# A change to a kernel

A Trainium2 kernel in Tile. Each change is traced through the code before it is run; then its result is given, and at the end why.

## The inputs

From the reference program:

~~~python
D_MODEL = 1024
BATCH = 1
SEQ = 512
DEPTH = 2
DEC_BATCH = 8
DEC_SEQ = 8
PAST_LEN = 1024
PAGE_SIZE = 128
N_EVEN = (DEPTH + 1) // 2
N_ODD = DEPTH // 2
A_WIDTH = D_MODEL // 2
CHUNK = 128
A_GROUPS = 4
A_GROUP_DIM = A_WIDTH // A_GROUPS
B_HEADS = 4
B_QK_DIM = 64
B_V_DIM = 2 * B_QK_DIM
B_WIDTH = B_HEADS * B_V_DIM
IN_EVEN_WIDTH = 2 * A_WIDTH + 2 * B_HEADS * 2 * B_QK_DIM + B_WIDTH
Q_BLOCK = 128
SCALE = B_QK_DIM ** -0.5
SSM_GROUP = 16
SSM_GROUPS = D_MODEL // SSM_GROUP
SSM_STATE = 64
D_FF = ((8 * D_MODEL // 3 + 255) // 256) * 256
EPS = 1e-6
kernel_name = 'hybrid_sgu_diffattn_s5_step'
_first_inputs = setup_inputs
_narrow_inputs = setup_inputs
~~~

The reference program's inputs, by name, type and shape:

~~~text
x_prompt: float32 [1, 512, 1024]
x_sample: float32 [8, 8, 1024]
cache_k: float32 [1, 80, 128, 4, 128]
cache_v: float32 [1, 80, 128, 4, 128]
page_table: int32 [8, 8]
state_ssm_re: float32 [1, 8, 64, 64]
state_ssm_im: float32 [1, 8, 64, 64]
norm_mix: float32 [2, 1024]
norm_ffn: float32 [2, 1024]
norm_final: float32 [1024]
w_in_even: float32 [1, 1024, 2560]
w_out_even: float32 [1, 1024, 1024]
sgu_norm: float32 [1, 512]
sgu_w: float32 [1, 4, 128, 128]
sgu_b: float32 [1, 4, 128]
lambda_q1: float32 [1, 64]
lambda_k1: float32 [1, 64]
lambda_q2: float32 [1, 64]
lambda_k2: float32 [1, 64]
attn_subln: float32 [1, 128]
ssm_a_re: float32 [1, 64, 64]
ssm_a_im: float32 [1, 64, 64]
ssm_log_dt: float32 [1, 64]
ssm_b_re: float32 [1, 64, 64, 16]
ssm_b_im: float32 [1, 64, 64, 16]
ssm_c_re: float32 [1, 64, 16, 64]
ssm_c_im: float32 [1, 64, 16, 64]
ssm_d: float32 [1, 1024]
w_glu: float32 [1, 1024, 2048]
b_glu: float32 [1, 2048]
w_ffn_in: float32 [2, 1024, 5632]
w_ffn_out: float32 [2, 2816, 1024]
~~~

## The kernel

This version passes the check below. Parts that the changes do not touch are left out, as marked.

~~~python
import math
from contextlib import ExitStack
import concourse.bass as bass
import concourse.tile as tile
from concourse import mybir
from concourse._compat import with_exitstack
from concourse.masks import make_identity
F32 = mybir.dt.float32
F32R = mybir.dt.float32r
I32 = mybir.dt.int32
AF = mybir.ActivationFunctionType
ALU = mybir.AluOpType
AX = mybir.AxisListType
P = 128
NT = 576
NP = 512
HF = 288
DM = 1024
KD = 8
FF = 2816
NF = 22
EPS = 1e-6
NB = 8
NCH = 72
NR, NA, NPG, NWR = 42, 19, 6, 2
FPARTS = ((0, 6), (6, 6), (12, 6), (18, 4))
class Driver:
    def __init__(self):
        self.sides = []
    def add(self, gen, pace):
        s = [gen, pace, 0.0]
        self.sides.append(s)
        return s
    def tick(self, amount=1.0):
        for s in list(self.sides):
            s[2] += s[1] * amount
            while s[2] >= 1.0 and s in self.sides:
                s[2] -= 1.0
                self.step(s)
    def step(self, s):
        try:
            next(s[0])
        except StopIteration:
            self.sides.remove(s)
    def drain(self, *which):
        todo = [s for s in self.sides if not which or s in which]
        while any(s in self.sides for s in todo):
            for s in todo:
                if s in self.sides:
                    self.step(s)
@with_exitstack
def kernel_body(ctx, tc, I, O, stop=None, dbg=None):
    nc = tc.nc
    V, A, G, PE, SP = nc.vector, nc.scalar, nc.gpsimd, nc.tensor, nc.sync
    cp = ctx.enter_context(tc.tile_pool(name="cp", bufs=1))
    wr = ctx.enter_context(tc.tile_pool(name="wr", bufs=NWR))
    wh = ctx.enter_context(tc.tile_pool(name="wh", bufs=2))
    ring = ctx.enter_context(tc.tile_pool(name="ring", bufs=NR))
    ap = ctx.enter_context(tc.tile_pool(name="ap", bufs=NA))
    pg = ctx.enter_context(tc.tile_pool(name="pg", bufs=NPG))
    sm = ctx.enter_context(tc.tile_pool(name="sm", bufs=6))
    rp = ctx.enter_context(tc.tile_pool(name="rp", bufs=1))
    pm = ctx.enter_context(tc.tile_pool(name="pm", bufs=3, space=bass.MemoryType.PSUM))
    ps = ctx.enter_context(tc.tile_pool(name="ps", bufs=5, space=bass.MemoryType.PSUM))
    dp = ctx.enter_context(tc.tile_pool(name="dp", bufs=1, space=bass.MemoryType.DRAM))
    cnt = [0]
    def nm(s):
        cnt[0] += 1
        return f"{s}_{cnt[0]}"
    def blk(name, shape=(P, NT), dt=F32):
        return ring.tile(list(shape), dt, tag="ring", name=nm(name))
    def ablk(name, shape=(P, NT), dt=F32):
        return ap.tile(list(shape), dt, tag="ap", name=nm(name))
    def small(name, n, dt=F32):
        return sm.tile([P, n], dt, tag=f"sm{n}", name=nm(name))
    def bank(name, shape=(P, 512)):
        return ps.tile(list(shape), F32, tag="bank", name=nm(name))
    def mbank(name):
        return pm.tile([P, 512], F32, tag="mm", name=nm(name))
    def const(name, shape, dt=F32):
        return cp.tile(list(shape), dt, tag=name, name=name)
    def half(t, hf):
        return t[:, HF * hf:HF * hf + HF]
    def h2(t):
        return t.rearrange("p (h c) -> p h c", h=2)
    def f32(t):
        return t.bitcast(F32)
    drv = Driver()
    ident = const("ident", [P, P])
    make_identity(nc, ident)
# ... lines 91 to 98 left out
    NV = r0
# ... lines 100 to 106 left out
    for hf in range(2):
        for i in range(5):
            n = P if i < 4 else 64
            src = I["x_prompt"][0, P * i:P * i + P] if i < 4 else I["x_sample"].rearrange("b t d -> (b t) d")
            xt[i][hf] = blk("xt", (P, 512))
            SP.dma_start(out=xt[i][hf][0:n], in_=src[:, 512 * hf:512 * hf + 512])
    def rsqrt(v, n, parts=P):
        ii = small("rsi", n, I32)[0:parts]
        V.tensor_scalar(ii, v.bitcast(I32), 1, None, op0=ALU.logical_shift_right)
# ... lines 116 to 125 left out
    def rstd_from(ssq, n, dim, parts=P):
        v = small("var", n)[0:parts]
        V.tensor_scalar(v, ssq, 1.0 / dim, EPS, op0=ALU.mult, op1=ALU.add)
        return rsqrt(v, n, parts)
    def bcast_rows(rstd):
        pb = [bank("rbp"), bank("rbq")]
        rb = rp.tile([P, NT], F32, tag="rb", name=nm("rb"))
        for i in range(5):
# ... lines 134 to 136 left out
            c = P * (i % 4)
            PE.matmul(pb[i // 4][:, c:c + n], lhsT=ones[0:n, :], rhs=dg[0:n, 0:n], start=True, stop=True)
            if i == 1:
                A.copy(rb[:, 0:256], pb[0][:, 0:256])
        A.copy(rb[:, 256:512], pb[0][:, 256:512])
        A.copy(rb[:, 512:NT], pb[1][:, 0:64])
        return rb
    def split(src, scale=None):
        hi = blk("hi", dt=F32R)
        lo = blk("lo", dt=F32R)
        if scale is None:
            A.copy(hi, src)
            V.tensor_tensor(lo, src, f32(hi), op=ALU.subtract)
        else:
            A.activation(hi, src, AF.Copy, scale=scale)
            V.scalar_tensor_tensor(lo, src, scale, f32(hi), op0=ALU.mult, op1=ALU.subtract)
        return hi, lo
    units = []
    def unit(pairs, nk, body, key=None):
        units.append(dict(w=pairs, nk=nk, body=body))
    def raw_load(u):
        t = wr.tile([P, 8, 256], F32, tag="raw", name=nm("raw"))
        o = 0
        for ap, k0, c0, n in u["load"]:
            nk = u["lnk"]
            SP.dma_start(out=t[:, 0:nk, o:o + n],
                         in_=ap[P * k0:P * (k0 + nk), c0:c0 + n].rearrange("(k p) c -> p k c", p=P))
            o += n
        u["raw"] = t
        return t
    def wsplit(raw, nk, o, lo_eng=None):
        hi = wh.tile([P, 8, P], F32R, tag="wh", name=nm("wh"))
        lo = wh.tile([P, 8, P], F32R, tag="wl", name=nm("wl"))
        src = raw[:, 0:nk, o:o + P]
        A.copy(hi[:, 0:nk], src)
        (lo_eng or V).tensor_tensor(lo[:, 0:nk], src, f32(hi[:, 0:nk]), op=ALU.subtract)
        return hi, lo
    def unit_mm(hl, xs, nk, evac, kmajor):
        hi, lo = hl
        pts = {}
        def mm(k, hf):
            if k == 0:
                pts[hf] = mbank("acc")
            xh, xl = xs[k]
            for wi, (w, x) in enumerate(((hi, xh), (hi, xl), (lo, xh))):
                PE.matmul(pts[hf][:, 0:HF], lhsT=w[:, k, :], rhs=half(x, hf),
                          start=(k == 0 and wi == 0), stop=(k == nk - 1 and wi == 2))
# ... lines 184 to 187 left out
                if k % 2 == 1:
                    yield
            for hf in range(2):
                evac(hf, pts[hf][:, 0:HF])
        else:
            for hf in range(2):
                for k in range(nk):
                    mm(k, hf)
                    if k == nk // 2:
                        yield
                yield
                evac(hf, pts[hf][:, 0:HF])
    class Stream:
        def __init__(self):
            self.q = []
            self.nl = 0
            self.nsp = 0
            self.done = 0
        def push(self, parts, nk, xs, evac, kmajor=False):
            ld = dict(load=parts, lnk=nk)
            for j in range(2):
                self.q.append(dict(ld=ld, j=j, nk=nk, xs=xs, evac=evac[j], km=kmajor and j == 0))
        def prefetch(self):
            while self.nl < len(self.q) and self.nl < self.done + 2 * NWR:
                u = self.q[self.nl]
                if u["j"] == 0:
                    raw_load(u["ld"])
                self.nl += 1
            while self.nsp < len(self.q) and self.nsp < self.done + 2:
                u = self.q[self.nsp]
                u["hl"] = wsplit(u["ld"]["raw"], u["nk"], P * u["j"], G if self.nsp < 2 else None)
                self.nsp += 1
        def run(self, upto):
            while self.done < upto:
                self.prefetch()
                u = self.q[self.done]
                for _ in unit_mm(u["hl"], u["xs"], u["nk"], u["evac"], u["km"]):
                    drv.tick()
                self.done += 1
    W = Stream()
    w_in = I["w_in_even"][0]
    gx = [None] * KD
    qT = [None] * 4
    kT = [None] * 4
    vbT = [None] * 4
    vT = [None] * 4
    uT = [None] * 4
    def ev_scaled(dst, i):
        def f(hf, pt):
            if hf == 0:
                dst[i] = blk("proj")
            V.tensor_tensor(half(dst[i], hf), pt, half(st0.need(), hf), op=ALU.mult)
        return f
    def push_in(dst, c0, j):
        W.push([(w_in, 0, c0 + 256 * j, 256)], KD, gx, [ev_scaled(dst, 2 * j), ev_scaled(dst, 2 * j + 1)],
               kmajor=(dst is qT and j == 0))
    for j in range(2):
        push_in(qT, 1024, j)
        push_in(kT, 1536, j)
        push_in(vbT, 2048, j)
    for dst, c0 in ((vT, 512), (uT, 0)):
        for j in range(2):
            push_in(dst, c0, j)
    W.prefetch()
    dX = [dp.tile([P, NT], F32, name=f"dX{k}") for k in range(KD)]
    ssq0 = small("ssq0", 10)
    V.memset(ssq0, 0.0)
    for hf in range(2):
        for i in range(5):
            n = P if i < 4 else 64
            junk = blk("junk", (P, 512))
            A.activation(junk[0:n], xt[i][hf][0:n], AF.Square, accum_out=ssq0[0:n, 2 * i + hf:2 * i + hf + 1])
    for k in range(KD):
        hf, c = k // 4, (k % 4) * P
        pa, pb = (bank("xT"), bank("xU")) if k % 2 == 0 else (mbank("xT"), bank("xU"))
        for i in range(4):
            PE.transpose(pa[:, P * i:P * i + P], xt[i][hf][:, c:c + P], ident)
        PE.transpose(pb[:, 0:64], xt[4][hf][0:64, c:c + P], ident[0:64, 0:64])
        hi = blk("gxh", dt=F32R)
        lo = blk("gxl", dt=F32R)
        x0 = blk("x")
        gk = g_mix0[:, k:k + 1]
        for pt, cs in ((pa, slice(0, NP)), (pb[:, 0:64], slice(NP, NT))):
            A.activation(hi[:, cs], pt, AF.Copy, scale=gk)
            V.scalar_tensor_tensor(lo[:, cs], pt, gk, f32(hi[:, cs]), op0=ALU.mult, op1=ALU.subtract)
            V.tensor_copy(x0[:, cs], pt)
        A.dma_start(out=dX[k], in_=x0)
        gx[k] = (hi, lo)
    class Stat0:
        rb = None
        def steps(self):
            yield
            s5 = small("s5", 5)
            V.tensor_reduce(s5, ssq0.rearrange("p (i h) -> p i h", h=2), axis=AX.X, op=ALU.add)
            r = rstd_from(s5, 5, DM)
            yield
            yield
            self.rb = bcast_rows(r)
        def start(self):
            self.gen = drv.add(self.steps(), 1.0)
        def need(self):
            if self.rb is None:
                drv.drain(self.gen)
            return self.rb
    st0 = Stat0()
    st0.start()
    def rows_out(srcT, h, po, smp):
        tp = bank("rows")
        for i in range(4):
            PE.transpose(tp[:, P * i:P * i + P], srcT[h][:, P * i:P * i + P], ident)
        tq = bank("rowt")
        PE.transpose(tq[0:64, 0:P], srcT[h][:, NP:NT], ident)
        t = blk("rows", (P, 4, P))
        A.copy(t, tp.rearrange("p (i d) -> p i d", i=4))
        V.tensor_copy(smp[:, h, :], tq[0:64, 0:P])
        SP.dma_start(out=po[0, 0].rearrange("(i p) h d -> h p i d", p=P)[h], in_=t)
        return t
    Vh = [None] * 4
    kn = ablk("kn", (P, 4, 64))
    Vs = ablk("Vs", (64, 4, P))
    ks = ablk("ks", (64, 4, P))
    def krows(h):
        V.tensor_copy(kn[:, h, :], kT[h][:, NP:NT])
        rows_out(kT, h, O[2], ks)
        if h == 3:
            SP.dma_start(out=O[4][0].rearrange("b t h d -> (b t) h d"), in_=ks)
    def vrows(h):
        Vh[h] = rows_out(vbT, h, O[3], Vs)
        if h == 3:
            SP.dma_start(out=O[5][0].rearrange("b t h d -> (b t) h d"), in_=Vs)
    sgn_b = blk("sgn_b", (P, 512))
    A.dma_start(out=sgn_b, in_=I["sgu_norm"][0:1].partition_broadcast(P).rearrange("p o d -> p (o d)"))
    sb_b = blk("sb_b", (P, 4, P))
    A.dma_start(out=sb_b, in_=I["sgu_b"][0:1].partition_broadcast(P).rearrange("p o g t -> p (o g) t"))
    sub_b = const("sub_b", [P, P])
    A.dma_start(out=sub_b, in_=I["attn_subln"][0:1].partition_broadcast(P).rearrange("p o d -> p (o d)"))
    lamt = blk("lamt", (P, 256))
    for n, key in enumerate(("lambda_q1", "lambda_k1", "lambda_q2", "lambda_k2")):
        A.dma_start(out=lamt[:, 64 * n:64 * n + 64], in_=I[key][0:1].partition_broadcast(P).rearrange("p o d -> p (o d)"))
    sgw = blk("sgw", (P, 4, P))
    A.dma_start(out=sgw, in_=I["sgu_w"][0].rearrange("g t s -> t g s"))
    ptt = blk("ptt", (P, 64, 2), I32)
    A.dma_start(out=ptt, in_=I["page_table"].rearrange("a b -> (a b)").bitcast(I32)
                .rearrange("(n two) -> n two", two=2).partition_broadcast(P))
    LAM0 = 0.8 - 0.6 * math.exp(-0.3 * 0)
    lamp = small("lamp", P)
    V.tensor_tensor(lamp.rearrange("p (a c) -> p a c", a=2), lamt.rearrange("p (a b c) -> p a b c", a=2, b=2)[:, :, 0, :],
                    lamt.rearrange("p (a b c) -> p a b c", a=2, b=2)[:, :, 1, :], op=ALU.mult)
    lams = const("lams", [P, 4])
    V.tensor_reduce(lams[:, 0:2], lamp.rearrange("p (a c) -> p a c", a=2), axis=AX.X, op=ALU.add)
    A.activation(lams[:, 0:2], lams[:, 0:2], AF.Exp)
    V.scalar_tensor_tensor(lams[:, 2:3], lams[:, 0:1], LAM0, lams[:, 1:2], op0=ALU.add, op1=ALU.subtract)
    V.tensor_scalar(lams[:, 3:4], lams[:, 2:3], -1.0, None, op0=ALU.mult)
    neglam = lams[:, 3:4]
    V.tensor_scalar(sub_b, sub_b, 1.0 - LAM0, None, op0=ALU.mult)
    cmask = const("cmask", [P, P])
    G.memset(cmask, 0.0)
    G.affine_select(out=cmask, in_=cmask, compare_op=ALU.is_ge, fill=-1e30, base=0, pattern=[[-1, P]], channel_multiplier=1)
    wps = bank("wps")
    for g in range(4):
        PE.transpose(wps[:, P * g:P * g + P], sgw[:, g, :], ident)
    WT = blk("WT", (P, 4, P))
    A.copy(WT, wps.rearrange("p (g t) -> p g t", g=4))
    G.affine_select(out=WT, in_=WT, compare_op=ALU.is_ge, fill=0.0, base=0, pattern=[[0, 4], [1, P]], channel_multiplier=-1)
    ri = const("ri", [P, 8], I32)
    G.iota(ri[:, 0:1], pattern=[[0, 1]], base=0, channel_multiplier=1)
    V.tensor_scalar(ri[:, 1:2], ri[:, 0:1], 7, None, op0=ALU.bitwise_and)
    V.tensor_scalar(ri[:, 2:3], ri[:, 0:1], 4, 1, op0=ALU.logical_shift_right, op1=ALU.bitwise_and)
    V.tensor_scalar(ri[:, 3:4], ri[:, 0:1], 3, 1, op0=ALU.logical_shift_right, op1=ALU.bitwise_and)
    V.tensor_scalar(ri[:, 4:5], ri[:, 0:1], 5, None, op0=ALU.logical_shift_right)
    rf = const("rf", [P, 8])
    V.tensor_copy(rf[:, 0:5], ri[:, 0:5])
    V.scalar_tensor_tensor(rf[:, 5:6], rf[:, 2:3], 8.0, rf[:, 1:2], op0=ALU.mult, op1=ALU.add)
    V.scalar_tensor_tensor(rf[:, 5:6], rf[:, 4:5], 16.0, rf[:, 5:6], op0=ALU.mult, op1=ALU.add)
    V.tensor_scalar(rf[:, 6:7], neglam, 1.0, None, op0=ALU.subtract)
    V.tensor_tensor(rf[:, 6:7], rf[:, 6:7], rf[:, 3:4], op=ALU.mult)
    V.tensor_scalar(rf[:, 6:7], rf[:, 6:7], 1.0, None, op0=ALU.add)
    sgn = rf[:, 6:7]
    coli = blk("coli", (P, P), I32)
    G.iota(coli, pattern=[[1, P]], base=0, channel_multiplier=0)
    colf = blk("colf", (P, P))
    V.tensor_copy(colf, coli)
    csel = const("csel", [P, 64])
    V.tensor_scalar(csel, colf[:, 0:64], rf[:, 5:6], None, op0=ALU.is_equal)
    maskw = const("maskw", [P, 14, 8])
    mtmp = small("mtmp", P, I32)
# ... lines 374 to 401 left out
    bps = bank("bps")
    PE.matmul(bps[0:64, 0:256], lhsT=r8.rearrange("p a b -> p (a b)"), rhs=w8.rearrange("p g a b -> p (g a b)"), start=True, stop=True)
    BD = blk("BD", (64, 4, 64))
    V.tensor_tensor(BD, bps[0:64, 0:256].rearrange("p (g c) -> p g c", g=4),
                    bmask.rearrange("p a b -> p (a b)").unsqueeze(1).to_broadcast([64, 4, 64]), op=ALU.mult)
    oT = [None] * 4
    ao = [None] * 8
    def prompt_attn(heads):
        def probs(h, i):
            n = P * (i + 1)
            es = []
            sums = small("sums", 2)
            for e in range(2):
                sp = bank("S")
                PE.matmul(sp[:, 0:n], lhsT=qT[h][64 * e:64 * e + 64, P * i:P * i + P],
                          rhs=kT[h][64 * e:64 * e + 64, 0:n], start=True, stop=True)
                V.tensor_tensor(sp[:, n - P:n], sp[:, n - P:n], cmask, op=ALU.add)
                m = small("m", 1)
# ... lines 420 to 439 left out
        def values(h, i, at, o):
            op = bank("O")
            for j in range(i + 1):
                PE.matmul(op[:, 0:P], lhsT=at[:, P * j:P * j + P], rhs=Vh[h][:, j, :],
                          start=(j == 0), stop=(j == i))
            V.tensor_copy(o[:, P * i:P * i + P], op[:, 0:P])
        def normed(h, o):
            sq = blk("osq", (P, 512))
            G.tensor_tensor(sq, o, o, op=ALU.mult)
            ss = small("oss", 4)
            V.tensor_reduce(ss, sq.rearrange("p (i d) -> p i d", i=4), axis=AX.X, op=ALU.add)
            r = rstd_from(ss, 4, P)
            o4 = o.rearrange("p (i d) -> p i d", i=4)
            V.tensor_tensor(o4, o4, sub_b.unsqueeze(1).to_broadcast([P, 4, P]), op=ALU.mult)
            V.tensor_tensor(o4, o4, r.unsqueeze(2).to_broadcast([P, 4, P]), op=ALU.mult)
        def out(h, o):
            tp = bank("oTp")
            for i in range(4):
                PE.transpose(tp[:, P * i:P * i + P], o[:, P * i:P * i + P], ident)
            oT[h] = blk("oT")
            A.copy(oT[h][:, 0:NP], tp)
        todo = [(h, i) for h in heads for i in range(4)]
        pr, at, o = {}, {}, {}
# ... lines 463 to 474 left out
                if i == 3:
                    normed(h, o[h])
                yield
            if 0 <= t - 4 < len(todo) and todo[t - 4][1] == 3:
                h = todo[t - 4][0]
                out(h, o.pop(h))
                yield
    def sample_attn():
        Qz = [ablk("Qz", (P, 2, NB, 32)) for _ in range(2)]
        for t in Qz:
            G.memset(t, 0.0)
        for h in range(4):
            for e in range(2):
                for par in range(2):
                    dst = Qz[h // 2][64 * e:64 * e + 64, h % 2, :, 16 * par + 8 * e:16 * par + 8 * e + 8]
                    dst = dst.rearrange("p (bp two) q -> p bp two q", two=2)[:, :, par, :]
                    src = qT[h][64 * e:64 * e + 64, NP:NT].rearrange("p (bp two q) -> p bp two q", two=2, q=8)[:, :, par, :]
                    V.tensor_copy(dst, src)
        OS = [ablk("OS", (P, 4, P)) for _ in range(2)]
        atn = ablk("atn", (64, 4, 80))
        G.memset(atn, 0.0)
        ckr = I["cache_k"][0].rearrange("n t h d -> (n t) (h d)")
        cvr = I["cache_v"][0].rearrange("n t h d -> (n t) (h d)")
        def gather(src, b, j, name):
            t = pg.tile([P, 512], F32, tag="pg", name=nm(name))
            G.indirect_dma_start(out=t, out_offset=None, in_=src,
                                 in_offset=bass.IndirectOffsetOnAxis(ap=pidx[:, 8 * b + j:8 * b + j + 1], axis=0))
            return t
        for bp in range(4):
            S = []
            mx = small("mx", 3)
            for c in range(2):
                sp = bank("ssc")
                for b2 in range(2):
                    b = 2 * bp + b2
                    pages = [gather(ckr, b, 4 * c + j, "kpg") for j in range(4)]
                    KT = []
                    for h in range(4):
                        tp = bank("ktp")
                        for j in range(4):
                            PE.transpose(tp[:, P * j:P * j + P], pages[j][:, P * h:P * h + P], ident)
                        kt = ablk("kt", (P, 512))
                        if h % 2 == 0:
                            A.copy(kt, tp)
                        else:
                            V.tensor_copy(kt, tp)
                        KT.append(kt)
                        yield
                    for h in range(4):
                        PE.matmul(sp[32 * h:32 * h + 32, :], lhsT=Qz[h // 2][:, h % 2, b, :], rhs=KT[h],
                                  start=(b2 == 0), stop=(b2 == 1), tile_position=(0, 32 * h))
                    yield
                V.reduce_max(mx[:, c:c + 1], sp, axis=AX.X)
                s = ablk("S", (P, 512))
                A.copy(s, sp)
                S.append(s)
            sp = bank("ssn")
            for b2 in range(2):
                for h in range(4):
                    PE.matmul(sp[32 * h:32 * h + 32, 0:64], lhsT=Qz[h // 2][:, h % 2, 2 * bp + b2, :], rhs=kn[:, h, :],
                              start=(b2 == 0), stop=(b2 == 1), tile_position=(0, 32 * h))
            sn = small("sn", 64)
            V.tensor_tensor(sn, sp[:, 0:64], maskw[:, 6 - 2 * bp:14 - 2 * bp, :].rearrange("p a b -> p (a b)"), op=ALU.add)
            V.reduce_max(mx[:, 2:3], sn, axis=AX.X)
            nmx = small("nmx", 1)
            V.reduce_max(nmx, mx, axis=AX.X)
            V.tensor_scalar(nmx, nmx, -0.125, None, op0=ALU.mult)
            sums = small("ssum", 3)
            for c in range(2):
                A.activation(S[c], S[c], AF.Exp, bias=nmx, scale=0.125, accum_out=sums[:, c:c + 1])
            A.activation(sn, sn, AF.Exp, bias=nmx, scale=0.125, accum_out=sums[:, 2:3])
            yield
            st = small("st", 1)
            V.tensor_reduce(st, sums, axis=AX.X, op=ALU.add)
            rc = small("src", 1)
            V.reciprocal(rc, st)
            V.tensor_tensor(rc, rc, sgn, op=ALU.mult)
            C = small("C", 64)
            V.tensor_scalar(C, csel, rc, None, op0=ALU.mult)
            yield
            tp = bank("satp")
            for c in range(8):
                PE.matmul(tp[:, 64 * c:64 * c + 64], lhsT=S[c // 4][:, P * (c % 4):P * (c % 4) + P], rhs=C, start=True, stop=True)
                if c == 3:
                    yield
            at = ablk("sat")
            G.memset(at[:, 512:528], 0.0)
            A.copy(at[:, 0:512], tp)
            tp = bank("satn")
            PE.matmul(tp[0:64, 0:64], lhsT=sn, rhs=C, start=True, stop=True)
            V.tensor_copy(atn[:, bp, 0:64], tp[0:64, 0:64])
            yield
            for b2 in range(2):
                b = 2 * bp + b2
                ob = bank("so")
                for j in range(8):
                    vp = gather(cvr, b, j, "vpg")
                    for h in range(4):
                        PE.matmul(ob[32 * h:32 * h + 32, 0:P], lhsT=at[:, 64 * j + 16 * h:64 * j + 16 * h + 32],
                                  rhs=vp[:, P * h:P * h + P], start=(j == 0), stop=(j == 7), tile_position=(0, 32 * h))
                    if j % 2 == 1:
                        yield
                A.copy(OS[b // 4][:, b % 4, :], ob[:, 0:P])
                yield
        for n in range(2):
            ob = bank("son")
            for j in range(4):
                b = 4 * n + j
                for h in range(4):
                    PE.matmul(ob[32 * h:32 * h + 32, P * j:P * j + P], lhsT=atn[:, b // 2, 16 * h:16 * h + 32],
                              rhs=Vs[:, h, :], start=True, stop=True, tile_position=(0, 32 * h))
            V.tensor_tensor(OS[n].rearrange("p a b -> p (a b)"), OS[n].rearrange("p a b -> p (a b)"), ob, op=ALU.add)
            yield
        for o in OS:
            sq = ablk("osq", (P, 4, P))
            G.tensor_tensor(sq, o, o, op=ALU.mult)
            ss = small("oss", 4)
            V.tensor_reduce(ss, sq, axis=AX.X, op=ALU.add)
            r = rstd_from(ss, 4, P)
            G.tensor_tensor(o, o, sub_b.unsqueeze(1).to_broadcast([P, 4, P]), op=ALU.mult)
            V.tensor_tensor(o, o, r.unsqueeze(2).to_broadcast([P, 4, P]), op=ALU.mult)
            yield
        while oT[3] is None:
            yield
        for n, o in enumerate(OS):
            tp = bank("soT")
            for j in range(4):
                PE.transpose(tp[:, P * j:P * j + P], o[:, j, :], ident)
            for h in range(4):
                for b2 in range(2):
                    src = tp.rearrange("p (bp two c) -> p bp two c", bp=2, two=2)[:, :, b2, 32 * h + 8 * b2:32 * h + 8 * b2 + 8]
                    dst = oT[h][:, NP + 32 * n:NP + 32 * n + 32].rearrange("p (bp two q) -> p bp two q", bp=2, two=2)[:, :, b2, :]
                    V.tensor_copy(dst, src)
            yield
    vn = []
    def v_norm():
        gv = vT
        for f in range(4):
            A.activation(gv[f], vT[f], AF.Gelu_apprx_tanh)
        ss = small("vss", 5)
        V.memset(ss, 0.0)
        for i in range(5):
            n = P if i < 4 else 64
            tp = bank("vtm")
            for f in range(4):
                PE.transpose(tp[0:n, P * f:P * f + P], gv[f][:, P * i:P * i + n], ident)
            t = blk("vn", (P, 512))
            V.tensor_copy(t[0:n], tp[0:n])
            junk = blk("junk", (P, 512))
            A.activation(junk[0:n], tp[0:n], AF.Square, accum_out=ss[0:n, i:i + 1])
            vn.append(t)
            yield
        r = rstd_from(ss, 5, 512)
        for i in range(5):
            n = P if i < 4 else 64
            V.scalar_tensor_tensor(vn[i][0:n], vn[i][0:n], r[0:n, i:i + 1], sgn_b[0:n], op0=ALU.mult, op1=ALU.mult)
            yield
        SP.dma_start(out=O[6][0].rearrange("b t d -> (b t) d"), in_=vn[4][0:64])
    def sgu():
        for g in range(4):
            u = uT[g]
            A.activation(u, u, AF.Gelu_apprx_tanh)
            pa, pb = bank("sg"), bank("sh")
            for i in range(4):
                PE.matmul(pa[:, P * i:P * i + P], lhsT=vn[i][:, P * g:P * g + P], rhs=WT[:, g, :], start=True, stop=True)
            PE.matmul(pb[:, 0:64], lhsT=vn[4][0:64, P * g:P * g + P], rhs=BD[:, g, :], start=True, stop=True)
            t = blk("sgt")
            V.tensor_tensor(t[:, 0:NP].rearrange("p (n t) -> p n t", n=4), pa.rearrange("p (n t) -> p n t", n=4),
                            sb_b[:, g, :].unsqueeze(1).to_broadcast([P, 4, P]), op=ALU.add)
            V.tensor_tensor(t[:, NP:NT].rearrange("p (n t) -> p n t", n=8), pb[:, 0:64].rearrange("p (n t) -> p n t", n=8),
                            sb_b[:, g, 0:8].unsqueeze(1).to_broadcast([P, 8, 8]), op=ALU.add)
            V.tensor_tensor(t, t, u, op=ALU.mult)
            ao[g] = split(t)
            yield
    def nat_view(t):
        return t.rearrange("p (h n t) -> p h n t", h=2, t=8)
    class Stat:
        def __init__(self):
            self.acc = rp.tile([P, 640], F32, tag="acc", name=nm("acc"))
            G.memset(self.acc[:, NT:640], 0.0)
            self.n = 0
            self.rb = None
            self.gen = None
        def add(self, x):
            if self.n == 0:
                A.activation(self.acc[:, 0:NT], x, AF.Square)
            else:
                q = blk("sq")
                A.activation(q, x, AF.Square)
                G.tensor_tensor(self.acc[:, 0:NT], self.acc[:, 0:NT], q, op=ALU.add)
            self.n += 1
        def tm(self):
            pb = bank("ssq")
            for i in range(5):
                PE.matmul(pb[:, i:i + 1], lhsT=self.acc[:, P * i:P * i + P], rhs=ones[:, 0:1], start=True, stop=True)
            return rstd_from(pb[:, 0:5], 5, DM)
        def steps(self):
            yield
            r = self.tm()
            yield
            yield
            self.rb = bcast_rows(r)
        def start(self):
            self.gen = drv.add(self.steps(), 1.0)
        def need(self):
            if self.rb is None:
                drv.drain(self.gen)
            return self.rb
    w_out = I["w_out_even"][0]
    xa = [None] * KD
    x1 = [None] * KD
    gx1 = [None] * KD
    st1 = Stat()
    def newx():
        return blk("x")
    def ev_a(m):
        def f(hf, pt):
            V.tensor_tensor(half(xa[m], hf), pt, half(xa[m], hf), op=ALU.add)
        return f
    def ev_o(m):
        def f(hf, pt):
            if hf == 0:
                x1[m] = newx()
            V.tensor_tensor(x1[m].rearrange("p (t h n) -> p h n t", t=8, h=2)[:, hf],
                            pt.rearrange("p (n t) -> p n t", t=8), nat_view(xa[m])[:, hf], op=ALU.add)
            if hf == 0:
                return
            gx1[m] = split(x1[m], g_ffn0[:, m:m + 1])
            st1.add(x1[m])
        return f
    xs_a, xs_o = [None] * 4, [None] * 4
    for mp in range(4):
        W.push([(w_out, 0, 256 * mp, 256)], 4, xs_a, [ev_a(2 * mp), ev_a(2 * mp + 1)])
    for mp in range(4):
        W.push([(w_out, 4, 256 * mp, 256)], 4, xs_o, [ev_o(2 * mp), ev_o(2 * mp + 1)])
    def side(gen, pace):
        return drv.add(gen, pace)
    W.run(6)
    for h in (0, 1):
        vrows(h)
    pat = side(prompt_attn((0, 1)), 1.3)
    for h in (0, 1):
        krows(h)
    W.run(12)
    for h in (2, 3):
        vrows(h)
        krows(h)
    samp = side(sample_attn(), 2.3)
    drv.drain(pat)
    pat = side(prompt_attn((2, 3)), 0.9)
    W.run(16)
    vno = side(v_norm(), 0.5)
    W.run(20)
    drv.drain(pat, vno)
    sg = side(sgu(), 1.0)
    drv.drain(sg)
    xs_a[:] = ao[0:4]
    for m in range(KD):
        xa[m] = blk("xa")
        tc.keep_in_program_order(SP.dma_start(out=xa[m], in_=dX[m]))
        if m % 2 == 1:
            W.run(20 + m + 1)
    drv.drain()
    for h in range(4):
        ao[4 + h] = split(oT[h])
    xs_o[:] = ao[4:8]
    if dbg and stop == "p2":
        for j in range(8):
            dbg(f"aoh{j}", ao[j][0])
            dbg(f"aol{j}", ao[j][1])
    if stop == "p2":
        return
    W.run(36)
    if stop == "p3":
        for j in range(8):
            dbg(f"x{j}", x1[j])
        return
    def push_ffn(l, gx, stat, xin, ev_last):
        wi, wo = I["w_ffn_in"][l], I["w_ffn_out"][l]
        cur = list(xin)
        nxt = {}
        for pi, (f0, nf) in enumerate(FPARTS):
            hs = [None] * nf
            sg = {}
            def ev_gate(f, sg=sg):
                def fn(hf, pt):
                    if hf == 0:
                        sg[f] = blk("tg")
                    t = sg[f]
                    V.tensor_tensor(half(t, hf), pt, half(stat.need(), hf), op=ALU.mult)
                    if hf == 1:
                        A.activation(t, t, AF.Silu)
                return fn
            def ev_up(f, hs=hs, sg=sg):
                def fn(hf, pt):
                    if hf == 0:
                        hs[f] = blk("tu")
                    t = hs[f]
                    V.tensor_tensor(half(t, hf), pt, half(stat.need(), hf), op=ALU.mult)
                    if hf == 1:
                        V.tensor_tensor(t, t, sg.pop(f), op=ALU.mult)
                        hs[f] = split(t)
                return fn
            def ev_mid(m):
                def fn(hf, pt):
                    if hf == 0:
                        nxt[m] = newx()
                    V.tensor_tensor(half(nxt[m], hf), pt, half(cur[m], hf), op=ALU.add)
                    if hf == 1:
                        cur[m] = nxt[m]
                return fn
            def ev_fin(m):
                def fn(hf, pt):
                    ev_last(m, hf, pt, cur[m])
                return fn
# ... lines 790 to 794 left out
    dG = [dp.tile([P, 8, P], F32, name=f"dG{k}") for k in range(KD)]
    dF = [dp.tile([P, 8, P], F32, name=f"dF{k}") for k in range(KD)]
    dZ = [dp.tile([8, 16, 240], F32, name=f"dZ{k}") for k in range(KD)]
    dL = [dp.tile([P, 8, P], F32, name=f"dL{k}") for k in range(KD)]
    dT = [dp.tile([P, 2, 512], F32, name=f"dT{k}") for k in range(4)]
    pp8 = const("pp8", [P, 3, 32])
    x2i = const("x2i", [P, NB, 64])
    MAGIC = 12582912.0
    def rnd(dst, src, scale):
        V.tensor_scalar(dst, src, scale, MAGIC, op0=ALU.mult, op1=ALU.add)
        V.tensor_scalar(dst, dst, MAGIC, None, op0=ALU.subtract)
    def expf(dst, src):
        n = 64
        xb = ablk("exb", (P, 9, 64))
        xi = iter(range(9))
        def small(name, n, dt=F32):
            t = xb[:, next(xi), :]
            return t if dt == F32 else t.bitcast(dt)
# ... lines 813 to 823 left out
        V.tensor_scalar(p, p, 1.0, None, op0=ALU.add)
        qi = small("eqi", n, I32)
        V.tensor_scalar(qi, q, 127.0, None, op0=ALU.add)
        V.tensor_scalar(qi, qi, 23, None, op0=ALU.logical_shift_left)
        V.tensor_tensor(dst, p, qi.bitcast(F32), op=ALU.mult)
    def sincos(sd, cd, th):
        n = 64
        xb = [ablk("scb", (P, 9, 64)) for _ in range(2)]
        xi = iter(range(18))
        def small(name, n, dt=F32):
            i = next(xi)
            return xb[i // 9][:, i % 9, :]
# ... lines 836 to 848 left out
        V.tensor_tensor(sn, sn, m, op=ALU.mult)
# ... lines 850 to 852 left out
        V.tensor_tensor(z, r, r, op=ALU.mult)
        t = small("stt", n)
        V.tensor_scalar(t, z, -1.9515295891e-4, 8.3321608736e-3, op0=ALU.mult, op1=ALU.add)
        V.tensor_tensor(t, t, z, op=ALU.mult)
        V.scalar_tensor_tensor(t, t, -1.6666654611e-1, z, op0=ALU.add, op1=ALU.mult)
        si = small("ssi", n)
        V.scalar_tensor_tensor(si, t, 1.0, r, op0=ALU.add, op1=ALU.mult)
        u = small("suu", n)
        V.tensor_scalar(u, z, 2.443315711809948e-5, -1.388731625493765e-3, op0=ALU.mult, op1=ALU.add)
        V.tensor_tensor(u, u, z, op=ALU.mult)
# ... lines 863 to 865 left out
        V.tensor_scalar(ci, u, 1.0, None, op0=ALU.add)
        w = small("sww", n)
        V.tensor_tensor(sd, si, cn, op=ALU.mult)
        V.tensor_tensor(w, ci, sn, op=ALU.mult)
        V.tensor_tensor(sd, sd, w, op=ALU.add)
        w2 = small("sw2", n)
        V.tensor_tensor(cd, ci, cn, op=ALU.mult)
        V.tensor_tensor(w2, si, sn, op=ALU.mult)
        V.tensor_tensor(cd, cd, w2, op=ALU.subtract)
    def cmul(E, dr, di, ar, ai, br, bi, tmp, conj=False):
        E.tensor_tensor(tmp[0], ar, br, op=ALU.mult)
        E.tensor_tensor(tmp[1], ai, bi, op=ALU.mult)
        E.tensor_tensor(tmp[2], ar, bi, op=ALU.mult)
        E.tensor_tensor(tmp[3], ai, br, op=ALU.mult)
        E.tensor_tensor(dr, tmp[0], tmp[1], op=ALU.subtract)
        E.tensor_tensor(di, tmp[2], tmp[3], op=ALU.add)
    def pp_view(t):
        return t.rearrange("p (k par pr) -> p k par pr", k=8, par=2)
    def s5_prep():
# ... lines 885 to 902 left out
        L = ablk("L", (P, 8, 64))
# ... lines 904 to 906 left out
        V.tensor_tensor(th, aim, dt, op=ALU.mult)
        V.tensor_tensor(t0, are, dt, op=ALU.mult)
# ... lines 909 to 913 left out
        PU = [ablk("PU", (P, 9, 64)) for _ in range(2)]
# ... lines 915 to 927 left out
        V.tensor_tensor(t0, are, are, op=ALU.mult)
        V.tensor_tensor(t1, aim, aim, op=ALU.mult)
        V.tensor_tensor(t0, t0, t1, op=ALU.add)
        V.reciprocal(t1, t0)
        V.tensor_scalar(t2, PU[0][:, 1, :], 1.0, None, op0=ALU.subtract)
        V.tensor_tensor(t0, t2, are, op=ALU.mult)
        V.tensor_tensor(t3, PU[1][:, 1, :], aim, op=ALU.mult)
        V.tensor_tensor(t0, t0, t3, op=ALU.add)
        V.tensor_tensor(fr, t0, t1, op=ALU.mult)
        V.tensor_tensor(t0, PU[1][:, 1, :], are, op=ALU.mult)
        V.tensor_tensor(t3, t2, aim, op=ALU.mult)
        V.tensor_tensor(t0, t0, t3, op=ALU.subtract)
        V.tensor_tensor(fi, t0, t1, op=ALU.mult)
        V.tensor_tensor(e8, er, er, op=ALU.mult)
        V.tensor_tensor(e8, e8, e8, op=ALU.mult)
        V.tensor_tensor(e8, e8, e8, op=ALU.mult)
# ... lines 944 to 950 left out
        for par in range(2):
            rows = slice(64 * par, 64 * par + 64)
            for dst, src in ((pp8[:, 0, :], e8), (pp8[:, 1, :], PU[0][:, 8, :]), (pp8[:, 2, :], PU[1][:, 8, :]),
                             (ph[:, 0, :], cs), (ph[:, 1, :], sn)):
                V.tensor_copy(dst[rows].rearrange("p (k pr) -> p k pr", k=8), pp_view(src)[rows, :, par, :])
        wpt = ablk("wp", (P, 2, 6, 32))
        wp = [wpt[:, c] for c in range(2)]
        m0, m1, m2 = (t0[:, 0:32], t1[:, 0:32], t2[:, 0:32])
        def unit_len(i):
            V.tensor_tensor(m0, wp[0][:, i, :], wp[0][:, i, :], op=ALU.mult)
            V.tensor_tensor(m1, wp[1][:, i, :], wp[1][:, i, :], op=ALU.mult)
            V.tensor_tensor(m0, m0, m1, op=ALU.add)
            V.tensor_scalar(m0, m0, -0.5, 1.5, op0=ALU.mult, op1=ALU.add)
            for c in range(2):
                V.tensor_tensor(wp[c][:, i, :], wp[c][:, i, :], m0, op=ALU.mult)
# ... lines 966 to 976 left out
        for kk in range(4):
# ... lines 978 to 986 left out
            for c in range(2):
                SP.dma_start(out=dT[kk][:, c, :], in_=tb[c].rearrange("p a n -> p (a n)"))
        def load_bc(hf):
            br = ablk("braw", (P, 32, 16))
            for c, key in enumerate(("ssm_b_re", "ssm_b_im")):
                SP.dma_start(out=br[64 * c:64 * c + 64], in_=I[key][0, 32 * hf:32 * hf + 32].rearrange("g p c -> p g c"))
            cs_ = ablk("cst", (P, 4, P))
            for c, key in enumerate(("ssm_c_re", "ssm_c_im")):
                SP.dma_start(out=cs_[:, :, 64 * c:64 * c + 64],
                             in_=I[key][0, 32 * hf:32 * hf + 32].rearrange("(k g) c p -> (g c) k p", k=4))
            return br, cs_
# ... lines 998 to 1011 left out
        V.tensor_tensor(dq3, dq3, eye16.unsqueeze(1).to_broadcast([P, 16, 16]), op=ALU.mult)
        for k in range(KD):
# ... lines 1014 to 1040 left out
            for hh in range(2):
                gs = slice(g0 + 4 * hh, g0 + 4 * hh + 4)
                js = slice(4 * hh, 4 * hh + 4)
                def outer(E1, E2, nd, X, Y, PWr, PWi, name):
                    f = ablk(name, (P, 4, nd, 16))
                    t = ablk("ft", (P, 4, nd, 16))
                    sh = [P, 4, nd, 16]
                    E1.tensor_tensor(f, X[:, js, :].unsqueeze(2).to_broadcast(sh),
                                     PWr[:, 0:nd, gs].rearrange("p d g -> p g d").unsqueeze(3).to_broadcast(sh), op=ALU.mult)
                    E2.tensor_tensor(t, Y[:, js, :].unsqueeze(2).to_broadcast(sh),
                                     PWi[:, 0:nd, gs].rearrange("p d g -> p g d").unsqueeze(3).to_broadcast(sh), op=ALU.mult)
                    V.tensor_tensor(f, f, t, op=ALU.add)
                    return f
                f = outer(V, G, 9, Cx, Cy, PU[0], PU[1], "Fn")
                SP.dma_start(out=dF[k][:, js, :], in_=f[:, :, 1:9, :].rearrange("p g d c -> p g (d c)"))
                gn = outer(V, G, 8, Bx, By, PU[0], PU[1], "Gn")
                yield
                for q in range(4):
                    j = 4 * hh + q
                    PE.matmul(kp[32 * q:32 * q + 32, hh, :], lhsT=Bx[:, j:j + 2, :].rearrange("p g c -> p (g c)"),
                              rhs=f[:, q, 0:8, :].rearrange("p d c -> p (d c)"), start=True, stop=True, tile_position=(0, 32 * q))
                tp = bank("gT")
                for q in range(4):
                    PE.transpose(tp[:, P * q:P * q + P], gn[:, q, :, :].rearrange("p d c -> p (d c)"), ident)
                gt = ablk("gt", (P, 4, P))
                A.copy(gt, tp.rearrange("p (g c) -> p g c", g=4))
                SP.dma_start(out=dG[k][:, js, :], in_=gt)
                yield
            kr = ablk("kr", (P, 2, P))
            A.copy(kr, kp)
            V.tensor_tensor(kr[:, :, 0:16], kr[:, :, 0:16], dq[:, k, :, :], op=ALU.add)
            for q in range(4):
                SP.dma_start(out=dZ[k].rearrange("(par pr) c n -> pr c par n", par=2)[q][:, :, 112:240], in_=kr[32 * q:32 * q + 16])
            yield
            for t in range(8):
                SP.dma_start(out=dL[k][16 * t:16 * t + 16], in_=dZ[k][:, :, 16 * t:16 * t + P].rearrange("g c n -> c g n"))
            yield
    x2 = [None] * KD
    U = [None] * KD
# ... lines 1080 to 1083 left out
    def ev_x2(m, hf, pt, xold):
        if hf == 0:
            x2[m] = newx()
        n = x2[m]
        V.tensor_tensor(half(n, hf), pt, half(xold, hf), op=ALU.add)
        if hf == 0:
            return
        xg = blk("xg")
        A.activation(xg, n, AF.Copy, scale=g_mix1[:, m:m + 1])
        st2.add(n)
        drv.add(u_steps(m, xg), 1.0)
    def u_steps(m, xg):
        yield
# ... lines 1097 to 1116 left out
    st1.start()
    W.run(n0 + 4)
    prep = drv.add(s5_prep(), 0.4)
    W.run(len(W.q))
    drv.drain()
    if stop == "p4":
        for j in range(8):
# ... lines 1124 to 1138 left out
    def ev_z2(m):
        def f(hf, pt):
            if hf == 0:
                zs[m] = blk("z2")
            A.activation(half(zs[m], hf), pt, AF.Sigmoid, bias=b_glu[:, 8 + m:9 + m])
        return f
    def ev_z1(m):
        def f(hf, pt):
            t = zs[m]
            V.scalar_tensor_tensor(half(t, hf), pt, b_glu[:, m:m + 1], half(t, hf), op0=ALU.add, op1=ALU.mult)
            if hf == 0:
                return
            x3[m] = newx()
            V.tensor_tensor(x3[m], x2[m], zs.pop(m), op=ALU.add)
            gx3[m] = split(x3[m], g_ffn1[:, m:m + 1])
            st3.add(x3[m])
        return f
# ... lines 1156 to 1159 left out
    def s5_load(k):
        def pair(src, name):
            ts = [ablk(name, (P, 4, P)) for _ in range(2)]
            for hf in range(2):
                SP.dma_start(out=ts[hf], in_=src[:, 4 * hf:4 * hf + 4, :])
            return ts
        gk = pair(dG[k], "Gk")
        fk = pair(dF[k], "Fk")
        tk = pair(dL[k], "Tk")
        if k % 2 == 0:
            for c in range(2):
                t = ablk("tabk", (P, 8, 64))
                SP.dma_start(out=t.rearrange("p a n -> p (a n)"), in_=dT[k // 2][:, c, :])
                tabs[k // 2, c] = t
        par[k] = (gk, fk, tk)
    def s5_v(k):
        u = U[k]
        V.tensor_tensor(u, u, ru.unsqueeze(1).to_broadcast([P, 8, NCH]), op=ALU.mult)
        gk = par[k][0]
        vp = [mbank("vp") for _ in range(2)]
        for ri in range(2):
            for pr in range(4):
                for pa in range(2):
                    PE.matmul(vp[ri][64 * pa:64 * pa + 64, NCH * pr:NCH * pr + NCH],
                              lhsT=gk[pa][:, pr, 64 * ri:64 * ri + 64], rhs=u[:, 4 * pa + pr, :],
                              start=True, stop=True, tile_position=(0, 64 * pa))
        vt = blk("Vt", (P, 2, 4, NCH))
        for ri in range(2):
# ... lines 1188 to 1200 left out
        def rot(src):
            t1 = blk("rt1", (P, 2, 4, 64))
            t2 = blk("rt2", (P, 2, 4, 64))
            V.tensor_tensor(t1, src, cb.unsqueeze(1).to_broadcast(sh), op=ALU.mult)
            G.tensor_tensor(t2, src, sb.unsqueeze(1).to_broadcast(sh), op=ALU.mult)
            return t1, t2
# ... lines 1207 to 1223 left out
    def s5_y(k, x2k):
        gk, fk, tk = par.pop(k)
        yp = [bank("yp") for _ in range(2)]
        for j in range(8):
            o = yp[j // 4][0:NCH, P * (j % 4):P * (j % 4) + P]
            PE.matmul(o, lhsT=U[k][:, j, :], rhs=tk[j // 4][:, j % 4, :], start=True, stop=False)
            PE.matmul(o, lhsT=x2k[:, j, :], rhs=fk[j // 4][:, j % 4, :], start=False, stop=True)
        ys = [blk("ys", (NCH, 4, 8, 16)) for _ in range(2)]
        for jh in range(2):
# ... lines 1233 to 1236 left out
    def s5_out(k, ys):
        g = blk("yg")
        for hf in range(2):
            yt = bank("yT")
            for t in range(4):
                PE.transpose(yt[:, NCH * t:NCH * t + NCH], ys[hf][:, t, :, :].rearrange("p j c -> p (j c)"), ident[0:NCH, 0:NCH])
            A.activation(half(g, hf), yt[:, 0:HF], AF.Gelu_apprx_tanh)
        if dbg and stop == "p5":
            dbg(f"x{k}", g)
        yg[k] = split(g)
# ... lines 1247 to 1259 left out
    def states_out():
# ... lines 1261 to 1272 left out
        V.tensor_tensor(t1, t1, vs, op=ALU.add)
# ... lines 1274 to 1287 left out
        for c in range(2):
            SP.dma_start(out=O[9 + c][0].rearrange("b g p -> (b g) p").rearrange("(i r) p -> r i p", r=P), in_=so[:, :, 64 * c:64 * c + 64])
        tp = bank("finT")
        PE.transpose(tp[0:64, 0:P], fin, ident)
        fo = blk("fo", (64, P))
        A.copy(fo, tp[0:64, 0:P])
        for c in range(2):
            SP.dma_start(out=O[7 + c][0, 0], in_=fo[:, 64 * c:64 * c + 64])
    drv.add(states_out(), 0.25)
    if stop == "p5":
        drv.drain()
        return
    W.run(len(W.q))
    if stop == "p6":
        drv.drain()
        for j in range(8):
            dbg(f"x{j}", x3[j])
# ... lines 1305 to 1308 left out
    def fin_steps(m, xg):
        yield
        yield
        tp, tq = bank("foT"), bank("foS")
        for i in range(4):
            PE.transpose(tp[:, P * i:P * i + P], xg[:, P * i:P * i + P], ident)
        PE.transpose(tq[0:64, 0:P], xg[:, NP:NT], ident)
        yo[m] = blk("yo", (P, 4, P))
        A.copy(yo[m], tp.rearrange("p (i c) -> p i c", i=4))
        V.tensor_copy(yso[m // 4][:, m % 4, :], tq[0:64, 0:P])
    x4 = {}
    def ev_x4(m, hf, pt, xold):
# ... lines 1321 to 1330 left out
        st4.add(n)
        drv.add(fin_steps(m, xg), 1.0)
    push_ffn(1, gx3, st3, x3, ev_x4)
    st3.start()
    W.run(len(W.q))
    drv.drain()
    r4 = st4.tm()
    for m in range(KD):
        if m % 2 == 0:
            V.tensor_tensor(yo[m], yo[m], r4[:, 0:4].unsqueeze(2).to_broadcast([P, 4, P]), op=ALU.mult)
        else:
            for i in range(4):
                A.activation(yo[m][:, i, :], yo[m][:, i, :], AF.Copy, scale=r4[:, i:i + 1])
        SP.dma_start(out=O[0][0].rearrange("(i p) d -> p i d", p=P)[:, :, P * m:P * m + P], in_=yo[m])
    for hf in range(2):
        V.tensor_scalar(yso[hf], yso[hf], r4[0:64, 4:5], None, op0=ALU.mult)
        SP.dma_start(out=O[1].rearrange("b t d -> (b t) d")[:, 512 * hf:512 * hf + 512], in_=yso[hf].rearrange("p a c -> p (a c)"))
_INS = ['x_prompt', 'x_sample', 'cache_k', 'cache_v', 'page_table', 'state_ssm_re', 'state_ssm_im',
        'norm_mix', 'norm_ffn', 'norm_final', 'w_in_even', 'w_out_even', 'sgu_norm', 'sgu_w', 'sgu_b',
# ... lines 1350 to 1352 left out
_OUTS = [((1, 512, 1024), 'float32'), ((8, 8, 1024), 'float32'),
# ... lines 1354 to 1358 left out
def _build(tc, args, **kw):
    kernel_body(tc, dict(zip(_INS, args)), args[len(_INS):], **kw)
def kernel(**inputs):
# ... lines 1362 to 1368 left out
    for name in _INS:
# ... lines 1370 to 1373 left out
        args.append(nc.dram_tensor(f"in_{name}_dram", a.shape, _mybir.dt.from_np(a.dtype), kind="ExternalInput").ap())
    for i, (shape, dtype) in enumerate(_OUTS):
        dt = _mybir.dt.from_np(_np.dtype(dtype))
        args.append(nc.dram_tensor(f"out_{i}_dram", shape, dt, kind="ExternalOutput").ap())
# ... lines 1378 to 1382 left out
~~~

## The check

Each version is built for the chip and then run in the instruction-level simulator with its race detector on. The run must end, and the outputs must be finite and agree with the reference within bounds. A version can fail by a data race, a semaphore race, a deadlock, NaN or inf, wrong values, a read of memory that it has not written, or a refusal by the build. The simulator fills memory that was never written with NaN and refuses most reads of bytes that still belong to an earlier tile. Tile gives a tile its slot at its first write; tiles of one tag take their slots in the order in which the code first writes them, while other ready work may be reordered; a deadlock over slots is found when the kernel is built. The race detector takes semaphore waits and drains, with what follows from them, as order. Queue order serves between TensorE's matmuls and transposes, except in the row-tile case below; on another engine it does not order a compute instruction's write after an earlier compute instruction's read, whatever the distance. It also counts as data races, when nothing orders them, two engines on one PSUM bank and 32-partition quadrant, reads included; two matmuls from different row tiles of one tiling mode into one bank and quadrant; and two Pool instructions in which different Q7 cores both read or both write the same 16 partitions, the cores being counted from each operand's start partition. A wait on an engine's compute instruction covers its earlier compute instructions. Most reads of SBUF or PSUM bytes last written under another tensor's name are refused, padding included.

## Change 1, to the kernel above

~~~diff
--- before.py
+++ after.py
@@ -23,6 +23,7 @@
 NB = 8
 NCH = 72
 NR, NA, NPG, NWR = 42, 19, 6, 2
+SP0, SP1 = 1.4, 1.2
 FPARTS = ((0, 6), (6, 6), (12, 6), (18, 4))
 class Driver:
     def __init__(self):
@@ -241,11 +242,7 @@
     def push_in(dst, c0, j):
         W.push([(w_in, 0, c0 + 256 * j, 256)], KD, gx, [ev_scaled(dst, 2 * j), ev_scaled(dst, 2 * j + 1)],
                kmajor=(dst is qT and j == 0))
-    for j in range(2):
-        push_in(qT, 1024, j)
-        push_in(kT, 1536, j)
-        push_in(vbT, 2048, j)
-    for dst, c0 in ((vT, 512), (uT, 0)):
+    for dst, c0 in ((qT, 1024), (kT, 1536), (vbT, 2048), (vT, 512), (uT, 0)):
         for j in range(2):
             push_in(dst, c0, j)
     W.prefetch()
@@ -709,23 +706,22 @@
         W.push([(w_out, 4, 256 * mp, 256)], 4, xs_o, [ev_o(2 * mp), ev_o(2 * mp + 1)])
     def side(gen, pace):
         return drv.add(gen, pace)
-    W.run(6)
+    W.run(4)
+    samp = side(sample_attn(), SP0)
+    W.run(8)
+    for h in range(4):
+        krows(h)
+    W.run(10)
     for h in (0, 1):
         vrows(h)
-    pat = side(prompt_attn((0, 1)), 1.3)
-    for h in (0, 1):
-        krows(h)
+    pat = side(prompt_attn((0, 1, 2, 3)), SP1)
     W.run(12)
     for h in (2, 3):
         vrows(h)
-        krows(h)
-    samp = side(sample_attn(), 2.3)
-    drv.drain(pat)
-    pat = side(prompt_attn((2, 3)), 0.9)
     W.run(16)
     vno = side(v_norm(), 0.5)
     W.run(20)
-    drv.drain(pat, vno)
+    drv.drain(vno)
     sg = side(sgu(), 1.0)
     drv.drain(sg)
     xs_a[:] = ao[0:4]
~~~

### Trace

**Step 1, the hunks.**
- Hunk 1 adds `SP0, SP1 = 1.4, 1.2`, two driver paces.
- Hunk 2 reorders the pushes. Units 0-3 are now qT, 4-7 kT, 8-11 vbT, 12-15 vT, 16-19 uT. Before, units 0-5 were q, k, vb for heads 0 and 1, and 6-11 the same for heads 2 and 3. Tiles come from tag `ring`.
- Hunk 3 starts `sample_attn` after `W.run(4)` at pace 1.4. It moves all four `krows` to after `W.run(8)` and `vrows(0,1)` to after `W.run(10)`. One `prompt_attn` covers four heads at 1.2, `vrows(2,3)` follow `W.run(12)`, and both drains of `pat` go. It touches `kn`, `ks`, `Vs` (tag `ap`), the page ring, tag `bank`, `Vh` and `oT`.

**Step 2, the push order.** Each push makes two queue entries with `j` 0 and 1, so five names times two pushes give 20 units. The w_out pushes still begin at unit 20, and `W.run(20 + m + 1)` keeps its meaning. `kmajor` holds only for `dst is qT and j == 0`, which is still the first unit. Weight columns go with `c0`, so each destination receives its own columns. The reorder closes by itself.

**Step 3, what `sample_attn` needs at its start.** Its first step copies from `qT[h][..., NP:NT]` for h = 0..3. The evacuations of units 0-3 write those halves, and `W.run(4)` has traced them. `pidx`, `csel`, `maskw` and `sgn` belong to the set-up before. `ident` is a constant. Nothing is missing in the first step.

**Step 4, who writes `kn`.** The tile comes from `kn = ablk("kn", (P, 4, 64))`. Its only printed writer is `V.tensor_copy(kn[:, h, :], kT[h][:, NP:NT])` inside `krows(h)`. The reader in `sample_attn` is `rhs=kn[:, h, :]` in the `ssn` matmuls. In the new code `krows` is called after `W.run(8)`, while the generator is stepped inside `W.run(8)`. Can the generator reach `ssn` before then?

Yields before `ssn` in bp = 0:
- For each (c, b2), the first h loop yields once per head, 4 times.
- One more `yield` follows the four score matmuls, making 5.
- The pairs (0,0), (0,1), (1,0), (1,1) give 4 × 5 = 20 yields.
- After the twentieth come `V.reduce_max(mx[:, c:c + 1], sp, ...)`, the copy to `s`, `sp = bank("ssn")` and the matmuls with `kn`. There is no yield between.

The first `next` runs up to yield 1, so step 20 stops at yield 20 and step 21 traces the `kn` matmuls.

**Step 5, how many steps `W.run(8)` gives.** It runs units 4, 5, 6 and 7. For them `km` is false, since `dst is qT` fails, so the printed `else` branch of `unit_mm` applies. Per half it yields at `k == nk // 2` (nk = 8, k = 4) and once more before `evac`. That is 2 per half and 4 per unit. `run` calls `drv.tick()` once for each yield, 16 ticks in all.

The side gains 1.4 a tick:
- tick 1: 1.4, one step;
- tick 2: 2.8, two steps in all;
- tick 5: 7.0, about seven;
- tick 10: 14.0, about fourteen;
- tick 15: 21.0, so step 20 or 21 by float rounding;
- tick 16: 22.4, 22 steps, and the loop `while s[2] >= 1.0` takes them all.

Step 21 therefore happens at tick 15 or 16, inside unit 7. Rounding cannot defer it, because 22.4 lies well above 21.

**Step 6, could anything delay the generator?** `step` calls `next` without condition. The only wait loop in `sample_attn` is `while oT[3] is None`, near its end. `Stat0.need` drains only `self.gen` and neither steps nor blocks this side. Unit 7 has not made its last evacuation when tick 16 fires, since the yield precedes `evac(hf, ...)`. So even `kT[3]` lacks its second half, which holds columns 512-575, the source of the `kn` copy. No call of `krows` is traced by then.

**Step 7, what that read meets.** The `ssn` matmuls for bp = 0 enter the program before any write of `kn`. Tile follows dependencies in traced order, so the later `krows` copies become writes after this read and supply nothing to it. The tile gets its slot at its first write, which is later still. The bytes read are either never written or those of another tile in tag `ap`. The values would feed `sn`, then `V.reduce_max(mx[:, 2:3], sn...)` and `Exp`, so NaN would follow downstream if the bytes were never written. The read itself comes first. In the earlier version `krows(2)` and `krows(3)` were called before `side(sample_attn(), 2.3)`, so every head of `kn` was in place.

**Step 8, the remaining moved reads, briefly.** `Vs` is read at `son`, after all four bp passes. One bp takes 20 + 1 + 1 + 1 + 1 + 10 = 34 yields, so `son` lies at about step 137. From unit 4 to unit 12 there are 32 ticks, about 44 steps, and `vrows(3)` comes right after. That is safe.

`Vh[2]` for `prompt_attn`: 8 ticks between units 10 and 12 at 1.2 give 9 steps. Head 2 starts at the ninth entry of `todo`, and its values come later. The loop is partly left out, but two printed yields belong to its iterations, so the margin looks wide.

`oT` is split only after the full `drv.drain()`, so removing the drains of `pat` loses no wait for it.

**Step 9, ring pressure.** Are 42 slots enough when qT and kT for four heads live longer? The 16 tiles of gx, the four vn-side sources, uT, `Vh`, the constants `sgn_b`, `sb_b`, `WT`, `BD` and `vn` come close to 42 once attention temporaries are added. The temporaries of `probs` and the pipelining of `todo` are in left-out lines, so the total cannot be formed. This stays a possible deadlock without evidence. For tag `ap`, the eight long-lived tiles (`kn`, `Vs`, `ks`, two `Qz`, two `OS`, `atn`) leave 11 of 19 for `kt`, `S` and `sat`, which is comfortable.

**Step 10, weighing.** The `kn` read at generator step 21 precedes its only writer on every schedule, since it is fixed by trace order. The slot deadlock in `ring` is only a possibility. The forecast is a refused read of memory that was never written or belongs to another tile, with NaN as the alternative naming of the same fault.

Verdict before the run: it reads memory that it has not written, or goes out of bounds (chance of passing: 4 in 100).

### Result

The version read memory that it had not written, or went out of bounds.

~~~text
RuntimeError: Attempt to read data for sbuf tensor kn_70_301 (id: 61) accessed memory that's potentially conflicting with
  - kt_153_772 (line 74, id: 136)
~~~

## Trying a fix

Steps 4 to 7 found this: the tensor read is `kn_70_301`, on bytes in tag `ap` conflicting with `kt_153_772`. The early `side(sample_attn(), SP0)` sets it off. A repair must hold `ssn` behind four `krows`; a wait there survives any pace.

~~~diff
--- before.py
+++ after.py
@@ -302,8 +302,10 @@
     Vh = [None] * 4
     kn = ablk("kn", (P, 4, 64))
+    kn_done = []
     Vs = ablk("Vs", (64, 4, P))
     ks = ablk("ks", (64, 4, P))
     def krows(h):
         V.tensor_copy(kn[:, h, :], kT[h][:, NP:NT])
+        kn_done.append(h)
         rows_out(kT, h, O[2], ks)
         if h == 3:
@@ -526,4 +528,6 @@
                 A.copy(s, sp)
                 S.append(s)
+            while len(kn_done) < 4:
+                yield
             sp = bank("ssn")
             for b2 in range(2):
~~~

Steps 21 and 22 now only yield; the `ssn` matmuls are traced after all four `kn` copies, so Tile orders them. No `ap` tile is first written in those two steps, so that order stays. `Vs` needs no guard: about step 137 against 44. The failing version was built, so `ring` found no deadlock there, and the sampler uses no `ring` tile. A two-step shift in `bank` order, or a later race, remains possible. Chance of passing: 83 in 100.

The patched version passed the check.

The run confirms the wait as a cure; no chip ran the patched version. At these paces the wait adds two yields to the sampler. Three forecast phrases are false: step 21 does not only yield, since it still runs `V.reduce_max` and `A.copy(s, sp)`, the first write of an `ap` tile, though still before `kn`; and the sampler allocates no `ring` tile but reads `qT` and writes `oT`. `Vs` at `son` still rests on paces alone and could take a like guard.

## Why change 1 failed

The deciding rules are the code's call order, which fixes what a read can depend on, and the check's statement that a tile gets its slot at its first write. In the kernel above, all four `krows` calls preceded `side(sample_attn(), 2.3)`.

A chip would be harmed (not run): no dependency on a write of `kn` exists for the `ssn` matmuls of bp = 0, so they would score the queries of the first two sample sequences against foreign bytes in place of the new keys.

The trace in hindsight. The forecast was right, by the true cause. Steps 4 and 5 decided it, and their counts hold, as does the count for `Vs` in step 8. Step 3 took the origin of `pidx` and `maskw` from partly left-out lines; the `Vh[2]` margin in step 8 rested on a left-out loop; step 9 could not total the `ring` tag. The patched version keeps the same push order and paces, so its pass settles that the possible `ring` deadlock does not arise there.

To carry over. When a paced generator is started earlier than the calls that fill a tile it reads, count its yields up to that read against the steps, ticks times pace, granted before those calls. A tile object that exists before its first write gives such a read nothing to wait for.
